# A change to a kernel

A Trainium2 kernel in raw Bass. Each change is traced through the code before it is run; then its result is given, and at the end why.

## The inputs

From the reference program:

~~~python
D_MODEL = 1024
BATCH = 1
SEQ = 1024
DEPTH = 1
DEC_BATCH = 8
DEC_SEQ = 1
PAST_LEN = 8192
PAGE_SIZE = 128
MLA_HEADS = 8
MLA_NOPE = 64
MLA_ROPE = 32
MLA_VDIM = 64
Q_LORA = 384
KV_LORA = 256
HG_HEADS = 4
HG_DK = 128
HG_DV = 128
HG_CHUNK = 32
MLA_WIDTH = MLA_HEADS * MLA_VDIM
HG_QK = HG_HEADS * HG_DK
HG_WIDTH = HG_HEADS * HG_DV
MIX_WIDTH = MLA_WIDTH + HG_WIDTH
OFF_CKV = Q_LORA
OFF_KR = OFF_CKV + KV_LORA
OFF_HG = OFF_KR + MLA_ROPE
IN_COLS = OFF_HG + 2 * HG_QK + 2 * HG_WIDTH
MEM_TOKENS = 256
MEM_HEADS = 4
MEM_HDIM = 128
D_FF = 2816
CONV_W = 3
Q_BLOCK = 128
ROPE_BASE = 10000.0
EPS = 1e-6
kernel_name = 'hybrid_mla_hgrn2_decode_step'
~~~

The reference program's inputs, by name, type and shape:

~~~text
x_prompt: float32 [1, 1024, 1024]
x_sample: float32 [8, 1, 1024]
mem_prompt: float32 [1, 256, 1024]
cache_ckv: float32 [1, 640, 128, 256]
cache_krope: float32 [1, 640, 128, 32]
page_table: int32 [8, 64]
cache_mem_k: float32 [1, 8, 256, 4, 128]
cache_mem_v: float32 [1, 8, 256, 4, 128]
state_hgrn: float32 [1, 8, 4, 128, 128]
state_conv: float32 [1, 8, 2, 2816]
norm_mix: float32 [1, 1024]
w_in: float32 [1, 1024, 2720]
norm_q: float32 [1, 384]
norm_kv: float32 [1, 256]
w_uq: float32 [1, 384, 8, 96]
w_uk: float32 [1, 256, 8, 64]
w_uv: float32 [1, 256, 8, 64]
hg_lb_raw: float32 [2, 512]
norm_hg: float32 [1, 128]
w_out: float32 [1, 1024, 1024]
norm_memx: float32 [1, 1024]
norm_mem: float32 [1, 1024]
w_mq: float32 [1, 1024, 4, 128]
w_mk: float32 [1, 1024, 4, 128]
w_mv: float32 [1, 1024, 4, 128]
w_mo: float32 [1, 4, 128, 1024]
norm_ffn: float32 [1, 1024]
w_up: float32 [1, 1024, 5632]
conv_w: float32 [1, 3, 2816]
conv_b: float32 [1, 2816]
w_down: float32 [1, 2816, 1024]
norm_final: float32 [1024]
~~~

## The kernel

This version passes the check below. Parts that the changes do not touch are left out, as marked.

~~~python
from contextlib import ExitStack
import numpy as np
import concourse.bass as bass
from concourse import mybir
ALU = mybir.AluOpType
ACT = mybir.ActivationFunctionType
AX = mybir.AxisListType.X
F32 = mybir.dt.float32
F32R = mybir.dt.float32r
I32 = mybir.dt.int32
U32 = mybir.dt.uint32
P = 128
# ... lines 13 to 16 left out
NS = 8
# ... lines 18 to 21 left out
NPG = 64
H = 8
NOPE, ROPE, VD = 64, 32, 64
QK = NOPE + ROPE
QL, KVL = 384, 256
KQ, KV = QL // P, KVL // P
# ... lines 28 to 38 left out
NF = FF // P
# ... lines 40 to 46 left out
GP = 16
NG = NPG // GP
GT = NS * NG
FPARTS = [range(0, 5), range(5, 10), range(10, 14), range(14, 18), range(18, 22)]
FSLOTS = 6
KSLOTS = 5
SLOTS = 6
ENDS = [(0, 384), (384, 768), (768, TT)]
def build_program(nc, i, o):
    ctx = ExitStack()
    with ctx:
# ... lines 58 to 66 left out
        def place(start, end, *items):
            out = []
            for name, shape, dt in items:
                out.append(at(name, shape, dt, start))
                start += (size(shape) + 31) // 32 * 32
            assert start <= end, (items[-1][0], start - end)
            return out
        ident = keep("ident", [P, P])
# ... lines 75 to 94 left out
        S0 = top[0]
# ... lines 96 to 100 left out
        A0 = top[0]
        XH = keep("XH", [P, KD, TT], F32R)
        XL = keep("XL", [P, KD, TT], F32R)
        A1 = B0 = top[0]
        B1 = 229344
        PS = ctx.enter_context(nc.psum_tensor("PS", [P, 8, 512], F32))
        xstage = place(B0, B1, *[(f"xstage{n}", [P, D], F32) for n in range(NT + 1)])
        crow, cvrow, scrow, pages, pager = place(B0 + (NT + 1) * 4096, B1, ("crow", [54, P], F32), ("cvrow", [88, P], F32), ("scrow", [16, FF], F32),
                                                 ("pages", [GT, GP], I32), ("pager", [GT, P], F32))
        HGO, t1, v0, vtok = place(B0, B1, ("HGO", [P, HG, TT], F32), ("t1", [P, TT], F32), ("v0", [P, TT], F32), ("vtok", [P, NT, P], F32))
        t0, tqa, t2, ketok, U0, AT, RM = place(
            B0 + (HG + 3) * TT * 4, B1, *[(n, [P, TT], F32) for n in ("t0", "tqa", "t2")], ("ketok", [P, NT, P], F32),
            ("U0", [P, 4, 4, P], F32), ("AT", [P, 2, 4, P], F32), ("RM", [P, P], F32))
        lbt, dec, smp = place(atail_at, atail_at + NF * 40, ("lbt", [P, 24], F32), ("dec", [P, 32], F32), ("smp", [P, 64], F32))
        Sst, U1, gden, gseed = place(XT0, W0, ("Sst", [P, 32, P], F32), ("U1", [P, 4, 4, P], F32), ("gden", [P, TT], F32), ("gseed", [P, TT], F32))
        tq, U = [tqa, SQ], [U0, U1]
        SB = at("SB", [P, NS, P], F32, S0 + 4128)
        OTMP = at("OTMP", [P, NS, P], F32, S0 + 3 * 4128)
        (cqr, ckvT, trig, cqh, cql) = place(
            B0 + HG * TT * 4, B1, ("cqr", [P, KQ, TT], F32), ("ckvT", [P, KV, TT], F32), ("trig", [P, TT], F32),
# ... lines 121 to 123 left out
        ckh, ckl0 = place(R1, Q0, ("ckh", [P, KV, TT], F32R), ("ckl0", [P, TT], F32R))
        Pr = place(R1, Q0, *[(f"Pr{n}", [P, T], F32) for n in range(2)])
        PT0, = place(R1 + KV * TT * 4, Q0, ("PT0", [P, NT, P], F32))
        MO, V, PT1 = place(Q0, B1, ("MO", [P, 4, TT], F32), ("V", [P, NT, 512], F32), ("PT1", [P, NT, P], F32))
        V1 = Q0 + 4 * TT * 4
        kro, ckvos = place(V1 + 16384, B1, ("kro", [P, NT + 1, ROPE], F32), ("ckvos", [NS, KVL], F32))
        ckvo, = place(S0, S0 + 2 * 4128, ("ckvo", [P, NT, KVL], F32))
        PT2, PT3 = (at(f"PT{n}", [P, NT, P], F32, a) for n, a in ((2, S0), (3, S0 + 2 * 4128)))
        PTr = [PT0, PT1, PT2, PT3]
        QK4, = place(A0, A1, ("QK4", [P, H // 2, 4, TT], F32))
# ... lines 134 to 137 left out
        cos4, sin4, ropeA = (at(n, [P, TT], F32, A0 + (4 * (h // 2) + 2 + h % 2) * TT * 4) for h, n in ((4, "cos4"), (5, "sin4"), (6, "ropeA")))
        ckl1 = at("ckl1", [P, TT], F32R, A0 + (2 * H - 1) * TT * 4)
        krraw = at("krraw", [P, TT], F32, XT0 + 24576)
        ropeB, ckl = RB1, [ckl0, ckl1]
        wuv = at("wuv", [P, KV, 512], F32, S0 + 3 * 4128)
        wuk = at("wuk", [P, KV, 512], F32, S0 + 2 * 4128)
        def page(n):
            return (f"rc{n}", [P, GP, KVL], F32), (f"rk{n}", [P, GP, ROPE], F32)
        PAIR = 4 * TT * 4
# ... lines 147 to 165 stand in the diff
        lprod = dsm[:, 96:100]
        nMx, snew, wnew, expd = dsm[0:NS, 104:136], dsm[0:NS, 136:144], dsm[0:NS, 168:200], dsm[0:NS, 200:328]
        sprod = dsm[0:NS, 328:392].rearrange("p (b h) -> p b h", b=NS)
# ... lines 169 to 176 stand in the diff
        BH, BL = place(B0, B1, ("BH", [P, KD, TT], F32R), ("BL", [P, KD, TT], F32R))
        qm, MKT, MV = place(A0, A1, ("qm", [P, MH, TT], F32), ("MKT", [P, MH, MT], F32), ("MV", [P, 2, ME], F32))
        M0 = A0 + MH * TT * 4 + 8192
        mraw0, mraw1, memT, mh, ml, mvT = place(M0, A1, ("mraw0", [P, D], F32), ("mraw1", [P, D], F32), ("memT", [P, KD, MT], F32),
                                                ("mh", [P, KD, MT], F32R), ("ml", [P, KD, MT], F32R), ("mvT", [P, MH, MT], F32))
        mraw = [mraw0, mraw1]
        omh, oml, Pm0, Pm1, = place(M0, A1, ("omh", [P, MH, TT], F32R), ("oml", [P, MH, TT], F32R),
                                    ("Pm0", [P, 2, MT], F32), ("Pm1", [P, 2, MT], F32))
        Pm = [Pm0, Pm1]
        mko, PTm0, PTm1, QS, prod, sc, scr, pm, sK0, sK1, sK2, *sV = place(
# ... lines 187 to 191 left out
        QB = place(S0, A0, *[(f"QB{n}", [P, ME], F32) for n in range(NS)])
        acth, actl, ab, ct, cu = place(A0, A1, ("acth", [P, FSLOTS, TT], F32R), ("actl", [P, FSLOTS, TT], F32R),
                                       ("ab", [P, TT + 2], F32), ("ct", [P, TT], F32), ("cu", [P, TT], F32))
        lasth, lastl = ([at(f"last{n}{c}", [P, 4, P], F32R, A0 + (m * FSLOTS + 4) * TT * 4 + c * 2048) for c in range(4)]
                        for m, n in enumerate("hl"))
        XG, *yst = place(B0, B1, ("XG", [P, KD, TT], F32), *[(f"yst{n}", [P, D], F32) for n in range(4)])
        cvs, = place(B0 + KD * TT * 4 + 4 * D * 4, B1, ("cvs", [10, FF], F32))
        def rows_of(h):
            return smp[:, 24 + 16 * (h % 2):40 + 16 * (h % 2)]
        def sem(name):
            return ctx.enter_context(nc.semaphore(name))
        psum_full = {"d": sem("dense_full"), "r": sem("rec_full")}
        freed = {n: sem(f"freed_{n}") for n in ("v", "s", "ms", "es", "rv", "rs", "gs")}
# ... lines 205 to 225 left out
        query_zero, kr_turned, kp_turned, half_turned = [sem(n) for n in ("query_zero", "kr_turned", "kp_turned", "half_turned")]
# ... lines 227 to 242 left out
        uses, nth, last_of = {}, {"d": 0, "r": 0, "v": 0, "s": 0, "ms": 0, "es": 0, "rv": 0, "rs": 0, "gs": 0}, {}
        def use(key, banks, by):
            before = [last_of[b] for b in banks if b in last_of]
            stream = "r" if by[0] == "r" else "d"
            nth[stream] += 1
            nth[by] += 1
            uses[key] = (nth[stream], banks, by, nth[by], before, stream)
            for b in banks:
                last_of[b] = (by, nth[by])
        dense_set = [0]
        def use_dense(key, by="v"):
# ... lines 254 to 260 left out
        def full(eng, key):
            eng.wait_ge(psum_full[uses[key][5]], uses[key][0])
        def emptied(eng, key):
            eng.wait_ge(freed[uses[key][2]], uses[key][3])
        def bank(key, n=0):
            return PS[:, uses[key][1][n], :]
        def chunks(key, lo=0, hi=P, n=CH):
            b = uses[key][1]
            return PS[lo:hi, b[0]:b[0] + NCH, 0:n]
        def scores_of(n):
            q, b = units[n][0], uses[("S", n)][1][0]
            if q < 2:
                return PS[:, b, :].rearrange("p (h k) -> p h k", h=2)[:, :, 0:(q + 1) * P]
            return PS[:, b:b + 2, 0:(q + 1) * P]
# ... lines 275 to 339 left out
        def weights(j):
            name, k = jobs[j][0], jobs[j][1]
            if in_last(name):
# ... lines 343 to 345 left out
                home, part = (ring_place[job_no[("a", NF - 1)]] + (c - 4) // 2) % 2, slice(512 * (c % 2), 512 * (c % 2) + 512)
                return tuple(ring[home][:, part].rearrange("p (k m) -> p k m", k=4) for ring in (whi, wlo))
# ... lines 348 to 395 left out
        for p2 in range(2, H // 2):
# ... lines 397 to 399 left out
        for p2 in range(H // 2):
# ... lines 401 to 407 left out
        for p2 in range(H // 2):
# ... lines 409 to 420 left out
        for n, (q, heads) in enumerate(units):
# ... lines 422 to 430 left out
            elif n == 4:
                use("qlat", [6], "v")
            elif n == 5:
                use("snew", [7], "v")
                use("ckvn", [6], "v")
        use(("po", len(units) - 1), [value_bank[len(units) - 1]], "s")
        def buffer_of(n):
            return n % 2 if n < 4 else n % 4
        def values_before(n):
            before = [m for m in range(n) if buffer_of(m) == buffer_of(n)]
            return value_unit(before[-1]) if before else None
# ... lines 442 to 458 stand in the diff
        use("lt", [6], "v")
        use("oT", [7], "v")
        for c in range(KD):
            use_dense(("out", c))
        for h in range(MH):
            if h in (1, 2):
                for half in range(2):
                    use(("mx", h - 1, half), [6 + half], "sv"[half])
            use_dense(("mq", h))
# ... lines 468 to 507 left out
        end_banks, end_uses = [*uses[("a", NF - 1)][1], 6, 7, *uses[("b", NF - 1)][1]], [0]
# ... lines 509 to 532 left out
        def load_weight(sp, j):
            if j >= 2:
                sp.wait_ge(w_split, j - 1)
            if j in (job_no[("out", 0)], job_no[("out", 1)]):
                full(sp, ("go", GT - 2))
            for c0, src in jobs[j][2]:
                m = src.shape[-1]
                sp.dma_start(wtile(wraw, j, jobs[j][1])[:, :, c0:c0 + m], src).then_inc(w_in_sem[j % 2], 16)
# ... lines 541 to 562 left out
        def _(sp):
            sp.dma_start(ident[:, :], i["ident"]).then_inc(ident_in, 16)
# ... lines 565 to 574 left out
            for j in range(2, len(jobs)):
                load_weight(sp, j)
                if j == job_no[("out", 1)]:
                    sp.dma_start(wuv[:, :, :], cols(w_uv, 0, H * VD)).then_inc(wuv_in, 16)
# ... lines 579 to 590 left out
                if j == job_no[("uk", H // 2 - 1)]:
                    sp.wait_ge(rstd_new, 3)
                    sp.dma_start(wuk[:, :, :], cols(w_uk, 0, H * NOPE)).then_inc(wuk_in, 16)
# ... lines 594 to 616 left out
                if j == job_no[("us", 1)]:
                    sp.wait_ge(rstd_new, 3)
                    sp.dma_start(wuv[:, :, :], cols(w_uv, 0, H * VD)).then_inc(wuv_in, 16)
# ... lines 620 to 629 left out
        def sequence_values(eng, step, b):
# ... lines 631 to 634 left out
            eng.tensor_tensor(Oacc[:, b, 0:KVL], Og[:, 0, :], Og[:, 1, :], ALU.add).then_inc(seq_o, 1)
            step(eng.tensor_tensor(lprod, lsum[:, NG * b:NG * b + NG], wgt, ALU.mult))
            step(eng.tensor_tensor(lprod[:, 0:2], lprod[:, 0:2], lprod[:, 2:4], ALU.add))
            eng.tensor_tensor(Oacc[:, b, KVL:KVL + 1], lprod[:, 0:1], lprod[:, 1:2], ALU.add).then_inc(seq_l, 1)
        @block.gpsimd
        def _(gp):
# ... lines 641 to 659 left out
            def load_pages(g):
                if g == 0:
                    emptied(gp, "idx")
                    gp.wait_ge(xt_out, 16)
                    gp.wait_ge(w_split, job_no[("uk", H // 2 - 1)] + 1)
# ... lines 665 to 681 left out
            for j in range(len(jobs)):
                if j == job_no[("out", 0)]:
                    for g in range(SLOTS + GT - NG):
                        if g < GT:
                            load_pages(g)
                        if g == 1:
                            emptied(gp, "qlat")
                            gp.memset(QD[:, :, :, :], 0.0).then_inc(query_zero, 1)
                            gp.memset(selR[:, :, :], 0.0).then_inc(query_zero, 1)
# ... lines 691 to 698 left out
        def _(pe):
# ... lines 700 to 737 left out
            def turn(key, tiles):
                begin(key)
                at_ = 0
                for tile in tiles:
                    w = tile.shape[0]
                    ins = pe.transpose(bank(key)[0:tile.shape[1], at_:at_ + w], tile, ident[0:w, 0:w])
                    at_ += w
                end(ins, uses[key][5])
# ... lines 746 to 785 left out
            def hg_out(h, half):
# ... lines 787 to 790 left out
                for n in range(4):
                    pe.matmul(bank(key)[:, n * P:n * P + P], AT[:, half, n, :], vtok[:, 4 * half + n, :], start=(n == 0), stop=False,
                              skip_group_check=True)
                for n in range(4):
                    c0 = n * P
# ... lines 796 to 874 left out
            for n in range(NT):
# ... lines 876 to 887 left out
                elif n == 5:
                    turn("ckvs", [ckvT[:, c, T:TT] for c in range(KV)])
                elif n == 6:
                    begin("krs")
                    end(pe.transpose(bank("krs")[0:NS, 0:ROPE], trig[96:P, T:TT], ident[96:P, 96:P]))
            def attention_scores(n):
# ... lines 894 to 897 left out
                for hh, h in enumerate(heads):
                    for c0 in range(0, w, 512):
                        c1 = min(w, c0 + 512)
                        if len(heads) == 1:
                            out = bank(key, c0 // 512)[:, 0:c1 - c0]
                        else:
                            out = scores_of(n)[:, hh, 0:w]
                        ins = pe.matmul(out, q_of(h)[0:QK, q * P:q * P + P], k_of(h)[0:QK, c0:c1], start=True, stop=True)
                end(ins)
            def turn_probabilities(n):
                q, heads = units[n]
                pe.wait_ge(p_new, n + 1)
                if len(heads) == 1:
                    for half in range(2):
                        turn(("pt", n, half), [Pr[n % 2][:, m * P:m * P + P] for m in range(4 * half, min(q + 1, 4 * half + 4))])
                else:
                    tiles = [[Pr[n % 2][:, 512 * hh + m * P:512 * hh + m * P + P] for m in range(q + 1)] for hh in range(2)]
                    if q < 2:
                        turn(("pt", n, 0), tiles[0] + tiles[1])
                    else:
                        for hh in range(2):
                            turn(("pt", n, hh), tiles[hh])
            def pair_values(n):
# ... lines 921 to 925 left out
                for m in range(q + 1):
                    for hh, h in enumerate(heads):
                        r = 64 * hh
                        ins = pe.matmul(PS[r:r + 64, uses[key][1][0], 0:P], V[:, m, h * VD:h * VD + VD], turned(n)[:, 4 * hh + m, :],
                                        start=(m == 0), stop=(m == q), skip_group_check=True)
                end(ins)
            def attention_values(n):
# ... lines 933 to 935 left out
                for m in range(q + 1):
                    for hh in range(2):
# ... lines 938 to 940 left out
                        ins = pe.matmul(PS[r:r + 64, uses[key][1][0], 0:P], V[:, m, c:c + VD], turned(n + hh - 1)[:, m, :],
                                        start=(m == 0), stop=(m == q), skip_group_check=True)
# ... lines 943 to 950 left out
            def latent_queries(n):
# ... lines 952 to 954 left out
                if 2 <= n < 4:
                    for m in (2 * n - 4, 2 * n - 3):
                        turn(("wk", m), [wuk[:, c, (2 * m + hh) * NOPE:(2 * m + hh + 1) * NOPE] for hh in range(2) for c in range(KV)])
                elif n == 4:
                    begin("qlat")
                    for m in range(4):
                        emptied(pe, ("wk", m))
                    for c in range(KV):
                        for h in range(H):
                            ins = pe.matmul(bank("qlat")[:, c * 64 + h * NS:c * 64 + h * NS + NS], wukT[0:NOPE, h, c * P:c * P + P],
                                            small[0:NOPE, 24 + h * NS:24 + h * NS + NS], start=True, stop=True)
                    end(ins)
                elif n == 5:
                    begin("snew")
                    emptied(pe, "qlat")
                    for c in range(KV):
                        pe.matmul(bank("snew")[0:NS, 0:64], small[:, 8 * c:8 * c + 8], qlat[:, c, :, :].rearrange("p b h -> p (b h)"),
                                  start=(c == 0), stop=False, skip_group_check=True)
                    end(pe.matmul(bank("snew")[0:NS, 0:64], krs0, qr[0:ROPE, :, :], start=False, stop=True, skip_group_check=True))
                    turn("ckvn", [small[:, 8 * c:8 * c + 8] for c in range(KV)])
            emptied(pe, ("uk", H // 2 - 1))
# ... lines 976 to 979 left out
            for n in range(len(units)):
                if n + 2 < len(units):
                    attention_scores(n + 2)
                turn_probabilities(n)
                if n - 1 in value_bank:
                    unit_values(n - 1)
                latent_queries(n)
            unit_values(len(units) - 1)
# ... lines 988 to 1019 stand in the diff
                pe.wait_ge(half_turned, g + 1)
                k = uses[key][1][0]
                for n in range(4):
                    if n == 2:
                        emptied(pe, ("gpt", g))
                    if (g, n) == (GT - 1, 2):
                        pe.wait_ge(c_diff, 1)
                        turn("m2", [expd])
                    for j in range(4):
                        ins = pe.matmul(PS[32 * j:32 * j + 32, k, 0:KVL], PTs[g % 2][:, n, 32 * j:32 * j + 32], rc[g % SLOTS][:, 4 * j + n, :],
                                        start=(n == 0), stop=(n == 3), skip_group_check=True)
# ... lines 1031 to 1041 left out
            turn("m1", [nmS])
# ... lines 1043 to 1050 left out
            def fin_at(b):
                return slice(32 * (b % 4), 32 * (b % 4) + 32), uses["fin"][1][b // 4]
# ... lines 1053 to 1056 left out
            for b in range(NS):
                r, k = fin_at(b)
                pe.matmul(PS[r, k, 0:KVL + 1], selF[:, b, :], Oacc[:, b, 0:KVL + 1], start=True, stop=False, skip_group_check=True)
            emptied(pe, ("go", GT - 1))
            r, k = fin_at(NS - 1)
            for g in range(NG):
                pe.matmul(PS[r, k, 0:KVL], selW[:, g, :], Og[:, g, :], start=False, stop=False, skip_group_check=True)
            for b in range(NS):
                r, k = fin_at(b)
                ins = pe.matmul(PS[r, k, 0:KVL + 1], WD[:, b, :], ckvN, start=False, stop=True, skip_group_check=True)
# ... lines 1067 to 1069 left out
            turn("lt", [latN[:, k, c * P:c * P + P] for k in range(2) for c in range(KV)])
# ... lines 1071 to 1074 left out
            for p2 in range(H // 2):
                for c in range(KV):
                    ins = pe.matmul(bank("oT")[:, p2 * 16:p2 * 16 + 16], wuv[:, c, p2 * P:p2 * P + P], lat[:, c, :, 2 * p2:2 * p2 + 2],
                                    start=(c == 0), stop=(c == KV - 1))
# ... lines 1079 to 1084 left out
            def memory_turns(h, t):
                if (h, t) == (1, 0):
                    sample_sums("memx")
                elif (h, t) in ((1, 1), (2, 0)):
                    pe.wait_ge(mem_in, 32)
                    for half in range(2):
                        turn(("mx", h - 1, half), [mraw[h - 1][:, (4 * half + k) * P:(4 * half + k + 1) * P] for k in range(4)])
# ... lines 1092 to 1102 left out
            for m in range(2):
                emptied(pe, ("mk", MH - 1))
                turn(("mko", m), [MKT[:, h, m * P:m * P + P] for h in range(MH)])
            for m in range(2):
                emptied(pe, ("mv", MH - 1))
                turn(("mvt", m), [mvT[:, h, m * P:m * P + P] for h in range(MH)])
            begin("qs")
            for h in range(MH):
                ins = pe.transpose(bank("qs")[0:NS, h * P:h * P + P], qm[:, h, T:TT], ident[:, :])
# ... lines 1112 to 1170 left out
            for kind, what in ffn_order():
# ... lines 1172 to 1177 left out
                elif what[0] < last:
                    part = FPARTS[what[0]]
                    dense(("down", *what), acth, actl, lambda t: pe.wait_ge(act_lo, part[t] + 1), tile=lambda t: part[t] % FSLOTS)
# ... lines 1181 to 1224 left out
        def _(act):
# ... lines 1226 to 1240 left out
            def rstd_columns(stage, out, width, between=lambda: None):
# ... lines 1242 to 1244 left out
                act.activation(SS[:, 0:T], PS[:, b:b + 2, :].rearrange("p b n -> p (b n)"), ACT.Identity, bias=eps[:, 0:1], scale=1.0 / width).then_inc(freed["s"], 1)
# ... lines 1246 to 1310 left out
            act.activation(RB1[:, 0:T], PS[:, b:b + 2, :].rearrange("p b n -> p (b n)"), ACT.Copy).then_inc(freed["s"], 1)
# ... lines 1312 to 1419 left out
            for p2 in range(2, H // 2):
                nope_out(p2)
            for c in range(KV):
# ... lines 1423 to 1429 left out
            rope_keys(range(4, H)).then_inc(krk_new, 1)
            full(act, "kro")
            act.activation(kro[:, 0:NT, :].rearrange("p n r -> p (n r)"), bank("kro")[:, 0:NT * ROPE], ACT.Copy).then_inc(freed["s"], 1)
            full(act, "krs")
            act.activation(kro[0:NS, NT, :], bank("krs")[0:NS, 0:ROPE], ACT.Copy).then_inc(freed["s"], 1)
# ... lines 1435 to 1440 left out
            def exp_scores(n):
# ... lines 1442 to 1446 left out
                if len(heads) == 1:
                    b0 = uses[("S", n)][1][0]
                    ins = act.activation(Pr[n % 2][:, 0:w], PS[:, b0:b0 + 2, :].rearrange("p b k -> p (b k)")[:, 0:w], ACT.Exp,
# ... lines 1450 to 1456 left out
            def copy_out(key, out, src):
                full(act, key)
                act.activation(out, src, ACT.Copy).then_inc(freed["s"], 1)
# ... lines 1460 to 1467 left out
            for n, (q, heads) in enumerate(units):
# ... lines 1469 to 1480 left out
                    act.activation(turned(n)[:, 0:m, :].rearrange("p m q -> p (m q)"), bank(key)[:, 0:m * P], ACT.Copy).then_inc(freed["s"], 1)
                if n + 2 < len(units):
                    exp_scores(n + 2)
                if n - 1 in value_bank:
                    values_out(n - 1)
                if n in (2, 3):
                    act.wait_ge(xt_out, 16)
                    m = 2 * n - 4
# ... lines 1489 to 1495 stand in the diff
                full(act, ("go", g))
# ... lines 1497 to 1505 stand in the diff
                act.wait_ge(seq_w, b + 1)
                act.wait_ge(seq_l, b)
                if b:
                    act.wait_ge(seq_o, b)
                act.activation(wgt, nmax[:, NG * b:NG * b + NG], ACT.Exp, bias=nmS[:, b:b + 1], scale=-1.0).then_inc(seq_wd, 1)
            def cat_high(n):
                t = (n + 4) % KD
                src = MO[:, t, :] if t < 4 else HGO[:, t - 4, :]
                act.activation(CHi[:, t, :], src, ACT.Copy).then_inc(cat_hi, 1)
            parts_out(0)
            for g in range(GT):
                group_exp(g)
                if g % NG == NG - 1:
                    sequence_weights(g // NG)
                if g + 1 < GT:
                    parts_out(g + 1)
                if g >= 2:
                    full(act, ("go", g - 2))
                full(act, ("gpt", g))
                act.activation(PTs[g % 2][:, 0:2, :].rearrange("p n k -> p (n k)"), bank(("gpt", g))[:, 0:256], ACT.Copy).then_inc(half_turned, 1)
                copy_out(("gpt", g), PTs[g % 2][:, 2:4, :].rearrange("p n k -> p (n k)"), bank(("gpt", g))[:, 256:512])
# ... lines 1527 to 1530 left out
            act.activation(wnew[:, 0:H], wnew[:, 0:H], ACT.Exp).then_inc(c_exp, 1)
# ... lines 1532 to 1541 left out
            for m in range(2):
                key = ("mx", m, 0)
                copy_out(key, memT[:, 0:4, m * P:m * P + P], bank(key).rearrange("p (k t) -> p k t", k=4))
# ... lines 1545 to 1547 left out
            for m in range(2):
                copy_out(("mko", m), mko[:, m, :], bank(("mko", m)))
            emptied(act, ("mko", 1))
            act.dma_start(o["mem_k_prompt"][0, 0].rearrange("(t p) h e -> p t (h e)", p=P), mko[:, :, :]).then_inc(mk_out, 16)
            for m in range(2):
                copy_out(("mvt", m), MV[:, m, :], bank(("mvt", m)))
# ... lines 1554 to 1571 left out
            for n in range(len(munits)):
                if n >= 2:
                    full(act, ("mpo", n - 2))
                copy_out(("mpt", n), PTm[n % 2][:, :, :].rearrange("p m q -> p (m q)"), bank(("mpt", n)))
# ... lines 1576 to 1646 left out
        def _(ve):
# ... lines 1648 to 1678 left out
            def split_and_sum(gain, src, hi, lo, n, before=lambda k: None):
                w = src.shape[2]
                for k in range(n):
# ... lines 1682 to 1688 left out
                    if k:
# ... lines 1690 to 1692 left out
                        ve.tensor_tensor(SS[:, 0:w], SS[:, 0:w], SQ[:, 0:w], ALU.add).then_inc(ss_done, 1)
# ... lines 1694 to 1705 left out
            ve.scalar_tensor_tensor(out=r, in0=var, scalar=1.5, in1=r, op0=ALU.add, op1=ALU.mult).then_inc(rstd_new, 1)
# ... lines 1707 to 1709 left out
            ve.tensor_tensor(SS[:, 0:T].rearrange("p (n t) -> p n t", n=NT), bc(ident[:, :], 1, NT), bc(small[:, 16:24], 2, P), ALU.mult).then_inc(ss_done, 1)
# ... lines 1711 to 1721 left out
            def refine(key, r, w=TT):
# ... lines 1723 to 1730 left out
                ve.scalar_tensor_tensor(out=r, in0=var, scalar=1.5, in1=r, op0=ALU.add, op1=ALU.mult).then_inc(rstd_new, 1)
# ... lines 1732 to 1737 left out
            def hg_denominator(h, t, ready, done):
                ve.wait_ge(ready, h + 1)
                ve.tensor_scalar(t[:, :], t[:, :], EMAX, 1.0, ALU.min, ALU.add).then_inc(done, 1)
# ... lines 1741 to 1798 left out
            def hg_mean_square(h, half):
                ve.wait_ge(o_sq, 2 * h + half + 1)
                ve.tensor_reduce(smp[:, 16:20], AT[:, half, :, :], AX, ALU.add).then_inc(o_ms, 1)
# ... lines 1802 to 1828 left out
            def hg_sample_out(h):
# ... lines 1830 to 1836 left out
                ve.tensor_reduce(OTMP[0:NS, 2, 0:1], OTMP[0:NS, 1, :], AX, ALU.add).then_inc(os_ms, 1)
# ... lines 1838 to 1908 left out
            for k in range(1, KQ):
# ... lines 1910 to 1913 left out
                ve.tensor_tensor(SS[:, :], SS[:, :], SQ[:, :], ALU.add).then_inc(ss_done, 1)
# ... lines 1915 to 1926 left out
            ve.tensor_tensor(SS[:, :], SS[:, :], SQ[:, :], ALU.add).then_inc(kv_sum, 1)
# ... lines 1928 to 1931 left out
            step(ve.tensor_tensor(trig[96:P, :], trig[96:P, :], krraw[96:P, :], ALU.add))
            ve.tensor_tensor(trig[96:P, :], trig[96:P, :], RB1[96:P, :], ALU.mult).then_inc(krT_new, 1)
            refine("stat_kv", RB2)
            for c in range(KV):
                ve.scalar_tensor_tensor(out=ckvT[:, c, :], in0=ckvT[:, c, :], scalar=gains[:, 43 + c:44 + c], in1=RB2[:, :],
                                        op0=ALU.mult, op1=ALU.mult).then_inc(kv_new, 1)
            for c in range(KV):
# ... lines 1939 to 1942 left out
            for g in range(2):
# ... lines 1944 to 1947 left out
                for n in range(4):
                    r = slice(32 * n, 32 * n + 32)
                    ins = ve.tensor_tensor(q_of(4 * g + n)[64:96, :], ropeA[r, :], ropeB[r, :], ALU.add)
                ins.then_inc(q_new, 1)
                ve.wait_ge(q_new, g + 1)
            emptied(ve, ("un", H // 2 - 1))
            ve.tensor_copy(small[:, 0:16].rearrange("p (c b) -> p c b", c=KV), ckvT[:, :, T:TT])
            ve.tensor_copy(small[96:P, 16:24], trig[96:P, T:TT])
            step(ve.tensor_copy(small[0:QK, 24:88].rearrange("p (a c b) -> p a c b", a=H // 2, c=2), QK4[0:QK, :, 0:2, T:TT]))
# ... lines 1957 to 1966 left out
            def softmax_max(n):
# ... lines 1968 to 1971 left out
                if len(heads) == 1:
                    b0 = uses[key][1][0]
                    diagonal = PS[:, b0 + q // 4, (q % 4) * P:(q % 4 + 1) * P]
                    step(ve.tensor_tensor(diagonal, diagonal, causal[:, :], ALU.add))
                    ve.tensor_reduce(small[:, 96 + 2 * (n % 4):97 + 2 * (n % 4)], PS[:, b0:b0 + 2, :].rearrange("p b k -> p (b k)")[:, 0:w], AX, ALU.max,
                                     negate=True).then_inc(p_max, 1)
                else:
                    diagonal, c = scores_of(n)[:, :, q * P:w], 96 + 2 * (n % 4)
                    step(ve.tensor_tensor(diagonal, diagonal, bc(causal[:, :], 1, 2), ALU.add))
                    ve.tensor_reduce(small[:, c:c + 2], scores_of(n), AX, ALU.max, negate=True).then_inc(p_max, 1)
# ... lines 1982 to 1998 left out
            for n, (q, heads) in enumerate(units):
# ... lines 2000 to 2016 left out
                    take(ve.tensor_copy(wukT[0:NOPE, 2 * m:2 * m + 2, :].rearrange("p h l -> p (h l)"), bank(("wk", m))[0:NOPE, :]))
                if n == 3:
                    ve.wait_ge(ckv_out, 32)
                    ve.tensor_copy(qr[:, :, :], small[64:96, 24:88].rearrange("p (h b) -> p b h", h=H))
                    ve.tensor_copy(krs0, small[96:P, 16:24])
                elif n == 4:
                    full(ve, "qlat")
                    take_now(ve.tensor_copy(qlat[:, :, :, :], bank("qlat")[:, 0:P].rearrange("p (c h b) -> p c b h", c=KV, h=H)))
                elif 6 <= n < 10:
# ... lines 2026 to 2033 stand in the diff
                elif n == 5:
                    full(ve, "snew")
                    take_now(ve.tensor_tensor(sprod, bank("snew")[0:NS, 0:64].rearrange("p (b h) -> p b h", b=NS), bc(ident[0:NS, 0:NS], 2, H), ALU.mult))
                    step(ve.tensor_reduce(snew, sprod.rearrange("p b h -> p h b"), AX, ALU.add))
                    full(ve, "ckvn")
                    take(ve.tensor_copy(ckvN[:, 0:KVL], bank("ckvn")[0:NS, 0:KVL]))
                    ve.memset(ckvN[:, KVL:KVL + 1], 1.0)
                    ve.memset(wnew, 0.0)
            def turn_rope_keys(g):
                ve.wait_ge(page_in[g % SLOTS], 32 * (g // SLOTS + 1))
                if g >= 2:
                    full(ve, ("pp", g - 2))
                ve.transpose(KRT[g % 2][:, :], rk[g % SLOTS][:, :, :].rearrange("p t r -> p (t r)")).then_inc(kr_turned, 1)
            def turn_key_pair(g, n):
                before = 4 * g + n - KSLOTS
                if before >= 0:
                    full(ve, ("pp", before // 4))
# ... lines 2051 to 2053 left out
                ve.transpose(KPT[(4 * g + n) % KSLOTS][:, :].rearrange("p (l t c) -> p l t c", l=2, t=GP),
                             rc[g % SLOTS][:, :, 64 * n:64 * n + 64].rearrange("p t (l c) -> p l t c", l=2)).then_inc(kp_turned, 1)
            def turn_last_slice(g, l):
                ve.transpose(KPT[(4 * g + 3) % KSLOTS][:, 512 * l:512 * l + 512].rearrange("p (t c) -> p t c", t=GP),
                             rc[g % SLOTS][:, :, 192 + 32 * l:224 + 32 * l]).then_inc(kp_turned, 1)
            def group_max(g):
                full(ve, ("ps", g))
                ve.tensor_reduce(nmax[:, g:g + 1], bank(("ps", g)), AX, ALU.max, negate=True).then_inc(g_max, 1)
                if g % NG == NG - 1:
                    b = g // NG
                    ve.wait_ge(g_max, g + 1)
                    ve.tensor_reduce(nmS[:, b:b + 1], nmax[:, NG * b:NG * b + NG], AX, ALU.min).then_inc(seq_w, 1)
            def sequence_total(b):
                ve.wait_ge(seq_wd, b + 1)
                step(ve.tensor_tensor(lprod, lsum[:, NG * b:NG * b + NG], wgt, ALU.mult))
                ve.tensor_reduce(Oacc[:, b, KVL:KVL + 1], lprod, AX, ALU.add).then_inc(seq_l, 1)
# ... lines 2070 to 2074 left out
            ve.tensor_reduce(sel32[:, :], ident[:, :].rearrange("p (j h) -> p h j", j=4), AX, ALU.add)
# ... lines 2076 to 2086 left out
            full(ve, "m1")
            step(ve.tensor_reduce(nMx, bank("m1")[0:NS, 0:P].rearrange("p (j h) -> p h j", j=4), AX, ALU.min))
            take_now(ve.scalar_tensor_tensor(out=nMx[:, 0:H], in0=snew, scalar=-1.0, in1=nMx[:, 0:H], op0=ALU.mult, op1=ALU.min))
            ve.tensor_copy(expd.rearrange("p (j h) -> p j h", j=4), bc(nMx, 1, 4)).then_inc(c_diff, 1)
            ve.tensor_tensor(wnew[:, 0:H], snew, nMx[:, 0:H], ALU.add).then_inc(c_new, 1)
# ... lines 2092 to 2098 left out
            full(ve, ("go", GT - 2))
# ... lines 2100 to 2104 left out
            ve.tensor_tensor(WD, bc(wnew, 1, NS), bc(ident[0:NS, 0:NS], 2, 32), ALU.mult)
            ve.wait_ge(c_fac, 1)
            step(ve.tensor_tensor(selF, bc(sel32[:, :], 1, NS), bc(fac, 2, 32), ALU.mult))
            ve.wait_ge(seq_l, NS)
            ve.tensor_tensor(selW, bc(selF[:, NS - 1, :], 1, NG), bc(wgt, 2, 32), ALU.mult).then_inc(sel_new, 1)
            cat_low(2), cat_low(3)
            full(ve, "fin")
            fin = PS[:, uses["fin"][1][0]:uses["fin"][1][0] + 2, :]
# ... lines 2113 to 2117 left out
            for c in range(KV):
                ins = ve.tensor_copy(lat[:, c, :, :].rearrange("p (k j) h -> p k j h", k=2),
                                     bank("lt").rearrange("p (k c j h) -> p c k j h", k=2, c=KV, j=4)[:, c, :, :, 0:H])
# ... lines 2121 to 2128 left out
            def residual(name):
                def add(k):
                    key = (*name, k)
                    full(ve, key)
                    take_now(ve.tensor_tensor(by3(XT[:, k, :]), chunks(key), by3(XT[:, k, :]), ALU.add))
# ... lines 2134 to 2161 left out
            def memory_max(n):
                full(ve, ("ms", n))
                c = 2 * (n % 4)
                ve.tensor_reduce(small[:, c:c + 2], bank(("ms", n)).rearrange("p (h m) -> p h m", h=2), AX, ALU.max, negate=True).then_inc(m_max, 1)
# ... lines 2166 to 2178 left out
            for n in range(len(munits)):
# ... lines 2180 to 2183 left out
                if n in sample_at:
                    b = sample_at[n]
                    ve.wait_ge(prod_new, b + 1)
                    ve.tensor_reduce(sc[:, :, MH * b:MH * b + MH], sK[b % 3][:, :, :].rearrange("p t (h e) -> p t h e", h=MH), AX, ALU.add).then_inc(prod_done, 1)
                elif n == 12:
                    full(ve, "sct")
                    ve.tensor_reduce(small[0:32, 40:41], bank("sct")[0:32, 0:MT], AX, ALU.max, negate=True).then_inc(s_max, 1)
# ... lines 2191 to 2246 left out
            def end_sum(cc, c):
# ... lines 2248 to 2251 left out
                ve.tensor_tensor(SS[:, a:b], SS[:, a:b], (SQ, RB2)[c % 2][:, a:b], ALU.add).then_inc(end_ss, 1)
# ... lines 2253 to 2300 left out
    ins, outs = {}, {}
    for name, a in arrays.items():
        ins[name] = nc.dram_tensor(f"in_{name}_dram", a.shape, mybir.dt.from_np(a.dtype), kind="ExternalInput").ap()
# ... lines 2304 to 2308 left out
~~~

## The check

Each version is built for the chip and then run in the instruction-level simulator with its race detector on. The run must end, and the outputs must be finite and agree with the reference within bounds. A version can fail by a data race, a semaphore race, a deadlock, NaN or inf, wrong values, a read of memory that it has not written, or a refusal by the build. The simulator fills memory that was never written with NaN and refuses most reads of bytes that still belong to an earlier tile.

## Change 1, to the kernel above

~~~diff
--- before.py
+++ after.py
@@ -147,19 +147,19 @@
         rc0, rk0, rk2, rk3, rk4 = place(W0, S0, *page(0), *[page(n)[1] for n in (2, 3, 4)])
         rc1, rk1, KPT3, QD, qlat, qr, selR = place(
             XT0, W0, *page(1), ("KPT3", [P, 1024], F32), ("QD", [P, 9, NS, 32], F32),
-            ("qlat", [P, KV, NS, H], F32), ("qr", [ROPE, NS, H], F32), ("selR", [P, 4, 32], F32))
+            ("qlat", [P, KV, NS, H], F32), ("qr", [ROPE, NS, H], F32), ("selR", [P, 2, 32], F32))
         rc2, sel32 = place(A0, A0 + PAIR, page(2)[0], ("sel32", [P, 32], F32))
         rc3, = place(A0 + PAIR, A0 + 2 * PAIR, page(3)[0])
         rc4, = place(A0 + 2 * PAIR, A0 + 3 * PAIR, page(4)[0])
-        pieces, KRT0, KPT0, KPT1, KPT2 = place(A0 + 3 * PAIR, A1, ("pieces", [P, 512], F32), ("KRT0", [P, 512], F32),
-                                               *[(f"KPT{n}", [P, 1024], F32) for n in range(3)])
+        pieces, KPT0, KPT1, KPT2 = place(A0 + 3 * PAIR, A1, ("pieces", [P, 2, 512], F32), *[(f"KPT{n}", [P, 1024], F32) for n in range(3)])
         Oacc, KPT4 = place(R1, Q0, ("Oacc", [P, NS, KVL + 1], F32), ("KPT4", [P, 1024], F32))
         KRT1, rk5 = place(S0 + 3 * 4128, A0, ("KRT1", [P, 512], F32), page(5)[1])
         rc5, Og = place(V1, B1, page(5)[0], ("Og", [P, NG, KVL], F32))
         rc, rk = [rc0, rc1, rc2, rc3, rc4, rc5], [rk0, rk1, rk2, rk3, rk4, rk5]
-        KPT, KRT = [KPT0, KPT1, KPT2, KPT3, KPT4], [KRT0, KRT1]
+        KPT = [KPT0, KPT1, KPT2, KPT3, KPT4]
         wukT = at("wukT", [P, H, KVL], F32, XT0 + GP * (KVL + ROPE) * 4)
-        Ps = place(S0, S0 + 4128, *[(f"Ps{n}", [P, 512], F32) for n in range(2)])
+        Ps, KRT0 = place(S0, S0 + 4128, ("Ps", [P, 512], F32), ("KRT0", [P, 512], F32))
+        KRT = [KRT0, KRT1]
         PTs = place(S0 + 2 * 4128, S0 + 3 * 4128, *[(f"PTs{n}", [P, 4, P], F32) for n in range(2)])
         dsm = at("dsm", [P, TT], F32, S0 + 4128)
         nmax, lsum, nmS, wgt, fac = (dsm[:, a:b] for a, b in ((0, 32), (32, 64), (64, 72), (80, 84), (88, 96)))
@@ -169,8 +169,8 @@
         ckvN = dsm[0:NS, 392:392 + KVL + 1]
         lat = dsm[:, 712:840].rearrange("p (c b h) -> p c b h", c=KV, b=NS)
         linv = dsm[:, 1008:1010]
-        selF, selW = Ps[0][:, 0:256].rearrange("p (b h) -> p b h", b=NS), Ps[0][:, 256:384].rearrange("p (g h) -> p g h", g=NG)
-        WD = Ps[1][0:NS, 0:256].rearrange("p (b h) -> p b h", b=NS)
+        selF, selW = Ps[:, 0:256].rearrange("p (b h) -> p b h", b=NS), Ps[:, 256:384].rearrange("p (g h) -> p g h", g=NG)
+        WD = KRT0[0:NS, 0:256].rearrange("p (b h) -> p b h", b=NS)
         latN = PTs[0][:, :, :].rearrange("p n k -> p (n k)").rearrange("p (k l) -> p k l", k=2)
         krs0 = dsm[0:ROPE, 968:976]
         CHi, CLo = place(A0, A1, ("CHi", [P, KD, TT], F32R), ("CLo", [P, KD, TT], F32R))
@@ -442,17 +442,17 @@
         def turned(n):
             return PTr[buffer_of(n)]
         def plan_values(g):
-            use(("go", g), [(6, 3)[g % 2]], "gs")
-        use(("pp", 0), [0], "s")
-        use(("ps", 0), [4], "s")
+            use(("go", g), [(6, 4)[g % 2]], "gs")
+        use(("pp", 0), [0, 1], "s")
+        use(("ps", 0), [5], "s")
         for g in range(GT):
             if g + 1 < GT:
-                use(("pp", g + 1), [(g + 1) % 2], "s")
+                use(("pp", g + 1), [2 * ((g + 1) % 2), 2 * ((g + 1) % 2) + 1], "s")
             use(("gpt", g), [7], "s")
             if g + 1 < GT:
-                use(("ps", g + 1), [4 + (g + 1) % 2], "s")
+                use(("ps", g + 1), [5], "s")
                 plan_values(g)
-        use("m1", [4], "v")
+        use("m1", [1], "v")
         use("m2", [0], "v")
         plan_values(GT - 1)
         use("fin", [6, 7], "v")
@@ -988,32 +988,37 @@
             def part_scores(g):
                 key = ("pp", g)
                 begin(key)
-                b, k = g // NG, uses[key][1][0]
+                b = g // NG
+                def product(part, j, s, keys, c0, c1, start, stop):
+                    r = slice(64 * part, 64 * part + 64)
+                    return pe.matmul(PS[32 * j:32 * j + 32, uses[key][1][part], c0:c1], QD[r, s, b, :], keys[r, :], start=start, stop=stop,
+                                     skip_group_check=True, tile_position=(64 * part, 32 * j))
                 pe.wait_ge(kr_turned, g + 1)
-                pe.matmul(PS[0:32, k, :], QD[:, 8, b, :], KRT[g % 2][:, :], start=True, stop=False, skip_group_check=True)
+                for part in range(2):
+                    product(part, 0, 8, KRT[g % 2][:, :], 0, 512, True, False)
                 for s in range(1, 8):
                     n, l, j = (s - 1) // 2, (s - 1) % 2, s % 4
                     if s % 2:
                         pe.wait_ge(kp_turned, 5 * g + (s + 1) // 2)
-                    pe.matmul(PS[32 * j:32 * j + 32, k, :], QD[:, s - 1, b, :], KPT[(4 * g + n) % KSLOTS][:, l * 512:l * 512 + 512],
-                              start=(s < 4), stop=False, skip_group_check=True)
+                    for part in range(2):
+                        product(part, j, s - 1, KPT[(4 * g + n) % KSLOTS][:, l * 512:l * 512 + 512], 0, 512, s < 4, False)
                 pe.wait_ge(kp_turned, 5 * g + 5)
                 for j in range(4):
-                    ins = pe.matmul(PS[32 * j:32 * j + 32, k, j * P:j * P + P], QD[:, 7, b, :],
-                                    KPT[(4 * g + 3) % KSLOTS][:, 512 + j * P:512 + j * P + P], start=False, stop=True, skip_group_check=True)
+                    for part in range(2):
+                        ins = product(part, j, 7, KPT[(4 * g + 3) % KSLOTS][:, 512 + j * P:512 + j * P + P], j * P, j * P + P, False, True)
                 end(ins)
             def sum_scores(g):
                 key = ("ps", g)
                 begin(key)
                 emptied(pe, ("pp", g))
-                for r in range(4):
+                for r in range(2):
                     for j in range(4):
-                        ins = pe.matmul(PS[32 * j:32 * j + 32, uses[key][1][0], r * P:r * P + P], selR[:, r, :],
-                                        pieces[:, j * P:j * P + P], start=(r == 0), stop=(r == 3), skip_group_check=True)
+                        ins = pe.matmul(PS[32 * j:32 * j + 32, uses[key][1][0], :].rearrange("p (a r c) -> p a r c", a=2, r=2)[:, :, r, :], selR[:, r, :],
+                                        pieces[:, :, j * P:j * P + P], start=(r == 0), stop=(r == 1), skip_group_check=True)
                 end(ins)
             def turn_weights(g):
                 emptied(pe, ("ps", g))
-                turn(("gpt", g), [Ps[g % 2][:, n * P:n * P + P] for n in range(4)])
+                turn(("gpt", g), [Ps[:, n * P:n * P + P] for n in range(4)])
             def group_values(g):
                 key = ("go", g)
                 begin(key)
@@ -1489,7 +1494,8 @@
                     copy_out(("wk", m), wukT[0:NOPE, 2 * m:2 * m + 2, :].rearrange("p h l -> p (h l)"), bank(("wk", m))[0:NOPE, :])
             values_out(len(units) - 1)
             def parts_out(g):
-                copy_out(("pp", g), pieces[:, :], bank(("pp", g)))
+                b0 = uses[("pp", g)][1][0]
+                copy_out(("pp", g), pieces[:, :, :], PS[:, b0:b0 + 2, :])
             def group_out(g):
                 if g % NG == 0 and g:
                     act.wait_ge(seq_o, g // NG)
@@ -1497,9 +1503,9 @@
                 act.activation(Og[:, g % NG, :], bank(("go", g))[:, 0:KVL], ACT.Copy).then_inc(freed["gs"], 1)
             def group_exp(g):
                 act.wait_ge(g_max, g + 1)
-                if g >= 2:
-                    full(act, ("gpt", g - 2))
-                act.activation(Ps[g % 2][:, :].rearrange("p (t r c) -> p r t c", t=4, r=4),
+                if g:
+                    full(act, ("gpt", g - 1))
+                act.activation(Ps[:, :].rearrange("p (t r c) -> p r t c", t=4, r=4),
                                bank(("ps", g)).rearrange("p (r t c) -> p r t c", t=4, r=4), ACT.Exp, bias=nmax[:, g:g + 1], accum_out=lsum[:, g:g + 1])\
                    .then_inc(freed["s"], 1)
             def sequence_weights(b):
@@ -2026,8 +2032,8 @@
                     r = n - 6
                     if r == 0:
                         ve.wait_ge(query_zero, 2)
-                        ve.tensor_reduce(selR[:, :, 0:H], ident[:, :].rearrange("p (j r h) -> p r h j", j=4, r=4), AX, ALU.add)
-                    own = QD[32 * r:32 * r + 32, :, :, H * r:H * r + H]
+                        ve.tensor_reduce(selR[:, :, 0:H], ident[:, :].rearrange("p (j r h) -> p r h j", j=4, r=4)[:, 0:2], AX, ALU.add)
+                    own = QD[32 * r:32 * r + 32, :, :, H * (r % 2):H * (r % 2) + H]
                     for a in range(4):
                         ve.tensor_copy(own[:, a:8:4, :, :], qlat[32 * a:32 * a + 32, :, :, :])
                     ve.tensor_copy(own[:, 8, :, :], qr[:, :, :])
~~~

### Trace

1. Hunks in order.
 - Placement: selR shrinks to [P,2,32]. pieces becomes [P,2,512] and KRT0 leaves A0+3*PAIR. Ps becomes one [P,512] buffer at S0, and KRT0 takes S0+2048.
 - Views: selF and selW are cut from Ps, and WD from KRT0.
 - Bank plan: pp takes two banks, [0,1] or [2,3]; ps takes 5, go takes 6 or 4, m1 takes 1.
 - PE: part_scores is split into two 64-row halves with tile_position; sum_scores runs two r steps of 256 columns; turn_weights reads the single Ps.
 - ACT: parts_out copies two banks; group_exp waits on gpt g-1.
 - Vector: selR keeps two r values; QD columns become H*(r%2).

2. Space. TT*4 = 4128, so PAIR = 16512, and A0+3*PAIR to A1 is 16512 bytes. pieces 4096 + 3*4096 = 16384, which fits. Ps 2048 + KRT0 2048 = 4096 of 4128, which fits. selR shrinks. No refusal comes from space.

3. Is the 64-row product the same sum? KPT and KRT hold 32x32 block transposes, so quadrant r holds the tokens gathered on partitions 32r to 32r+31. QD columns H*(r%2) keep the two quadrants of one part apart; columns 16-31 stay zero from the memset of QD. For r=3: part 1, rows 8-15 of each output quadrant. This is consistent.

4. Flags and banks in part_scores. Slice 0 starts j=0, s=1,2,3 start j=1,2,3, s=4..7 add, and the last loop adds 128 columns per j. Each part has its own bank, `uses[key][1][part]`, so each bank and quadrant has exactly one start. The Trainium skill's PSUM page states that different row tiles may not access one bank at the same time. Part 0 and part 1 write different banks, so this rule is kept. Row positions 0 and 64 equal the operand start partitions, and column position 32*j equals the output start, as the TensorE page asks.

5. sum_scores. pieces[:, :, j*P:j*P+P] is [128,2,128]; the output view is (a r c) with r fixed, [32,2,128]. Both have 256 columns. r=0 starts and clears the bank's quadrant; r=1 lands on clear bits and overwrites. The output index 2a+r is the old quadrant number. selR[:, 0:2] of "p r h j" slices r after all of p, so the reduce gives [128,2,8], the shape of selR[:, :, 0:H]. The values agree.

6. Single Ps: can ACT overwrite it too early? group_exp(1) waits `full(act, ("gpt", g - 1))`, which is gpt 0, the transposes that read Ps. For g=31 it waits gpt 30. PE's turn_weights(g) waits for ps g to be emptied. No cycle appears: gpt g-1 needs ps g-1, not ps g. Bank 5 alone: ps g+1 must follow the release of ps g by group_exp(g), which PE also awaits before gpt g.

7. pieces is overwritten by parts_out(g+1) after group_exp(g), which waits g_max, incremented after `full(ve, ("ps", g))`. That closes the write after read on pieces.

8. Counter order. The calls to use() keep their order, so nth values for "s" stay pp0, ps0, pp1, gpt0, ps1, which matches the ACT queue. m1 in bank 1 follows pp 30 (banks 0,1), m2 in bank 0 likewise, and last_of carries those releases. fin on 6,7 is unchanged.

9. selF over Ps: Ps now carries group 31, where Ps[0] ended with group 30. `full(ve, ("go", GT - 2))` alone is planned before gpt 31. Vector has already passed `full(ve, "m1")`, planned after gpt 31 in the same stream, and matmuls complete in order. So the gpt 31 reads are done. WD over KRT0: the last reader is pp 30, also before m1. Closed.

10. KRT0's new bytes, S0+2048 to S0+4096. Who else holds them just before? `PT2, PT3 = ... ((2, S0), (3, S0 + 2 * 4128))` puts PT2 [P,8,P] at S0 to S0+4096, so KRT0 covers tiles 4 to 7 of PT2. PT2 is PTr[2], used by units with n%4 == 2 from n=6 on. pair_values reads turned(n)[:, 4 * hh + m, :], and with hh=1 this is tile 4 and up; the single-head form reads turned(n + hh - 1)[:, m, :], which reaches tile 4 when q >= 4. Either form can touch KRT0's half.

11. What orders the first KRT0 write after those reads? turn_rope_keys(0) waits only `page_in[g % SLOTS]` at 32; the pp wait applies for g >= 2. The printed waits of load_pages(0) are idx, xt_out and w_split, none tied to the last attention values. So the page arrival does not order it.

12. Does the vector loop order it? The helper is defined after the unit loop. The last full that the loop would need is the last unit's "pt" (n = L-1), since the final "po" is planned "s" and taken by ACT in values_out. PE's queue in the last trip is turn_probabilities(L-1), then unit_values(L-2) if it is in value_bank, then unit_values(L-1). So a wait on the last pt does not cover those final value matmuls. The unit list is left out. With q<4 in head pairs (4*4=16) and q>=4 in single heads (8*4=32), the form in scores_of and the score code suggests 48 units; unit 46 then uses PT2, and its values are read after the last pt completes.

13. Does the old placement need that wait? Old KRT0 and KPT0-2 lay over the QK4 pair 3, whose readers are score matmuls, covered by vector's full of the last S. KPT4 overlaps PT0 (R1+8256 on), read for unit 44, whose values PE issues before turn 47, so the last pt covers it. Ps over PT2 is written by ACT, after its own values_out(last) wait. Thus the old layout is ordered without any vector wait on the final po, while the new KRT0 is the first vector write over PT2. Lines 2070-2074 and part of 2076-2086 are left out, and so could hold one; no printed line does.

14. Forecast. Arithmetic, banks, flags, counters and space close. The open fault is the vector transpose into KRT0 for group 0 against PE's last reads of PT2: different engines, the same bytes, and no printed wait between them. It would be met at the start of the page phase. A pass would need an unprinted wait that covers those reads, such as one on the last "po", before turn_rope_keys(0). A data race is the likelier outcome.

Verdict before the run: it fails with a data race (chance of passing: 36 in 100).

### Result

The version failed with a data race.

~~~text
RaceCondition: Single-core race (core 0)
WRITE(KRT0_164) without proper synchronization with prior op READ(PT2_126) which is PE instruction #3156, but this WRITE is only synchronized with PE instructions through #3146.
Prior Instruction I-5831 :  PE Matmult wait:S[freed_v]>=97 out=[dt.float32@PS_set+265216:[[4096, 64], [1, 128]]] in=[dt.float32@PT2_126_set+512:[[1024, 128], [1, 128]], dt.float32@V_121_set+2496:[[4096, 128], [1, 64]]] start_tensor_calc=False stop_tensor_calc=False tile_size=(128, 64) tile_position=(0, 64) 
Current Instruction I-19146 : DVE StreamTranspose wait:S[page_in0]>=32 out=[dt.float32@KRT0_164_set:[[512, 128], [1, 512]]] in=[dt.float32@rk0_137_set:[[512, 128], [1, 512]]]  update:S[kr_turned]++1
~~~

## Trying a fix

Steps 10 to 13 found this. The WRITE is `turn_rope_keys(0)`, holding only `page_in0` at 32. The READ, PE #3156 at PT2+512, is tile 4, KRT0's first byte; vector's order ends at #3146. Group 0 needs a wait on the last "po".

~~~diff
--- before.py
+++ after.py
@@ -2047,4 +2047,6 @@
                     ve.memset(wnew, 0.0)
             def turn_rope_keys(g):
+                if g == 0:
+                    full(ve, ("po", len(units) - 1))
                 ve.wait_ge(page_in[g % SLOTS], 32 * (g // SLOTS + 1))
                 if g >= 2:
~~~

The last "po" is counted on PE's dense stream after every value matmul, so the wait covers all reads of PT2. PE issues those matmuls before `part_scores(0)`, so no cycle with `kr_turned` appears, and no semaphore count or space total moves. The remaining risk is a fault later in the page phase, in left-out lines that rely on the old banks or on the two old Ps buffers; the printed ones close, so a pass is likelier. Chance of passing: 80 in 100.

The patched version passed the check.

The run confirms that the wait orders group 0's write behind the last value matmuls, and that no further fault shows in the simulator; nothing was run on a chip. The patch cures the fault and keeps every hunk of the change. It puts the first rope-key transpose, and the Vector work queued behind it, after those matmuls. The other hunks passed only together, so none is proven alone.

## Why change 1 failed

The rule is on the Trainium skill's architecture page: engines run in parallel and are ordered only through semaphores, so the first write to a moved buffer must be ordered by semaphores, directly or through a chain, after another engine's last read of the old bytes. Before the change KRT0 lay over QK4, whose readers are score matmuls that the Vector engine had already awaited. On a chip, probabilities still being read could be lost.

The trace in hindsight. The trace's forecast was right. Steps 10 to 12 decided it: the shared bytes, the page wait alone, and value matmuls after the last transposes.

Step 5 names selR where the slice `[:, 0:2]` is taken of the rearranged view of ident. Step 12's 48 units and unit 46, and step 13's unit 44, rested on left-out lines; the message confirms PT2 but gives no unit number. The failure settles that no unprinted wait stood in the way.

The patched version passed with the bank, flag, selR and single-Ps edits unchanged, which supports steps 3 to 9 in the simulator.

To carry over. When a buffer moves onto bytes of an earlier phase, find the last reader of those exact bytes and check that the engine making the first write, in its first trip, is ordered past that reader, by its own wait or through a chain of semaphores; another engine's wait on the neighbouring half serves only through such a chain.
